# A change to a kernel

A Trainium2 kernel in raw Bass. Each change is traced through the code before it is run; then its result is given, and at the end why.

## The inputs

From the reference program:

~~~python
D_MODEL = 1024
BATCH = 1
SEQ = 256
DEPTH = 2
CHUNK = 64
Q_BLOCK = 128
EPS = 1e-6
A_HEADS = 4
A_QK_DIM = 32
A_V_DIM = 64
B_HEADS = 6
B_DIM = 64
CONV_WIDTH = 4
C_HEADS = 6
C_Q_LORA = 192
C_KV_LORA = 128
C_NOPE = 64
C_ROPE = 32
C_V_DIM = 64
ROPE_THETA = 10000.0
D_MIX = A_HEADS * A_V_DIM + B_HEADS * B_DIM + C_HEADS * C_V_DIM
IN_SIZES = (A_HEADS * A_QK_DIM, A_HEADS * A_QK_DIM, A_HEADS * A_QK_DIM, A_HEADS * A_QK_DIM, A_HEADS * A_V_DIM,
            B_HEADS * B_DIM, B_HEADS * B_DIM, B_HEADS * B_DIM, B_HEADS * B_DIM, B_HEADS, B_HEADS,
            C_Q_LORA, C_KV_LORA, C_ROPE)
IN_WIDTH = sum(IN_SIZES)
D_FF = 3584
N_EXPERTS = 8
TOP_K = 2
EXPERT_BLOCK = 256
kernel_name = "hybrid_hymba_diff_mlstm_mla_moe_block"
~~~

The reference program's inputs, by name, type and shape:

~~~text
x: float32 [1, 256, 1024]
c: float32 [1, 1024]
positions: int32 [1, 256]
w_ada: float32 [2, 2, 1024, 3072]
b_ada: float32 [2, 2, 3072]
g_norm: float32 [2, 4, 1024]
w_in: float32 [2, 1024, 2668]
w_out: float32 [2, 1024, 1024]
lam_q1: float32 [2, 32]
lam_k1: float32 [2, 32]
lam_q2: float32 [2, 32]
lam_k2: float32 [2, 32]
g_diff: float32 [2, 64]
w_conv: float32 [2, 4, 768]
b_conv: float32 [2, 768]
b_igate: float32 [2, 6]
b_fgate: float32 [2, 6]
g_mlstm: float32 [2, 384]
g_q_lat: float32 [2, 192]
g_kv_lat: float32 [2, 128]
w_uq: float32 [2, 192, 576]
w_ukv: float32 [2, 128, 768]
w_gate_d: float32 [1, 1024, 3584]
w_up_d: float32 [1, 1024, 3584]
w_down_d: float32 [1, 3584, 1024]
w_router: float32 [1, 1024, 8]
b_router: float32 [1, 8]
w_gate_e: float32 [1, 8, 1024, 3584]
w_up_e: float32 [1, 8, 1024, 3584]
w_down_e: float32 [1, 8, 3584, 1024]
~~~

## The kernel

This version passes the check below. Parts that the changes do not touch are left out, as marked.

~~~python
from contextlib import ExitStack
import numpy as np
import concourse.bass as bass
from concourse import mybir
F32 = mybir.dt.float32
F32R = mybir.dt.float32r
I32 = mybir.dt.int32
U32 = mybir.dt.uint32
ALU = mybir.AluOpType
ACT = mybir.ActivationFunctionType
AX = mybir.AxisListType
P = 128
T, D, L = 256, 1024, 2
TB = T // P
KD = D // P
CHUNK, EPS = 64, 1e-6
AH, AQ, AV = 4, 32, 64
BH, BD, CW = 6, 64, 4
CH, CQL, CKV, CN, CR, CV = 6, 192, 128, 64, 32, 64
FF, NE = 3584, 8
NEG = -1.0e30
# ... lines 22 to 24 left out
LAM0 = [0.8 - 0.6 * float(np.exp(-0.3 * l)) for l in range(L)]
SC_A, SC_B, SC_C = AQ ** -0.5, BD ** -0.5, (CN + CR) ** -0.5
ARENA = 23808
SLOTS, SW = 7, 256
FT = FF // P
STAGES = FT // 2
EARLY = SLOTS - D // SW
USES = 3 * STAGES
SPLITS = 5
PARTS = SPLITS * 2 * (D // P) * SW + 4 * T
NVAR = (32, 64, 128, 160, 192, 256)
# ... lines 36 to 42 stand in the diff
PI_2 = float(np.float32(np.floor((TWO_PI - PI_1) * 2 ** 22) / 2 ** 22))
PI_3 = float(np.float32(TWO_PI - PI_1 - PI_2))
PI_LOW = 3.1415925
def const_table():
    t = np.zeros((P, C_END), np.float32)
    i = np.arange(P)
# ... lines 49 to 56 stand in the diff
    for m in range(CR // 2):
        t[CN + CR // 2 + m, C_ROT + m] = -1.0
        t[CN + m, C_ROT + CR // 2 + m] = 1.0
    f = (10000.0 ** (-np.arange(0, CR, 2) / CR)).astype(np.float32)
    t[CN:CN + CR, C_FREQ] = np.concatenate([f, f])
    return t
PT_GN, PT_WC, PT_BC, PT_BADA, PT_C, PT_GML, PT_GKV, PT_GQ, PT_GD, PT_BG, PT_LAM, PT_RB, PT_WR, PT_END = np.cumsum(
    [0, 64, 48, 12, 96, 8, 6, 2, 4, 2, 4, 8, NE, KD * 32]).tolist()
def pack_params(inputs):
    t = np.zeros((P, PT_END), np.float32)
# ... lines 67 to 76 left out
    for l in range(L):
# ... lines 78 to 81 left out
        t[0:BH, PT_BG + 2 * l] = inputs["b_igate"][l]
        t[0:BH, PT_BG + 2 * l + 1] = inputs["b_fgate"][l]
        for i, name in enumerate(("lam_q1", "lam_q2", "lam_k1", "lam_k2")):
            t[0:AQ, PT_LAM + i * L + l] = inputs[name][l]
# ... lines 86 to 88 left out
def weight_uses():
# ... lines 90 to 94 left out
    def mixer(l):
# ... lines 96 to 103 left out
    mixer(0)
# ... lines 105 to 111 left out
    mixer(1)
# ... lines 113 to 121 left out
def pack_weights(inputs):
# ... lines 123 to 138 left out
    return np.concatenate(parts).reshape(1, -1)
def pack_experts(inputs):
    uses = expert_uses()
    out = np.empty((NE, len(uses), P, KD * SW), np.float32)
    tall = {k: inputs[f"w_{k}_e"][0].reshape(NE, KD, P, STAGES, SW) for k in ("gate", "up")}
    flat = inputs["w_down_e"][0].reshape(NE, STAGES, 2, P, D)
    for i, (kind, s, *half) in enumerate(uses):
        if kind == "down":
            out[:, i].reshape(NE, P, 2, D)[...] = flat[:, s].transpose(0, 2, 1, 3)
        else:
            for g, name in enumerate(("gate", "up")):
                k = slice(half[0] * KD // 2, (half[0] + 1) * KD // 2)
                out[:, i].reshape(NE, P, KD // 2, 2, SW)[:, :, :, g] = tall[name][:, k, :, s].transpose(0, 2, 1, 3)
    return out.reshape(NE * len(uses) * P, KD * SW)
W_IN_ORDER = [(COL_LAT, 256), (COL_LAT + 256, LATW - 256), (COL_Q, 256), (COL_Q + 256, 256), (COL_VA, 256),
# ... lines 154 to 156 left out
ADA_MIXER = [[(0, 2), (1, 0), (1, 1), (1, 2)], [None, (3, 0), (3, 1), (3, 2)]]
ADA_NORM = [None, (2, 0), (2, 2), None]
ADA_DENSE = (2, 1)
ADA_ORDER = ADA_START + ADA_MIXER[0] + [ADA_NORM[1], ADA_DENSE, ADA_NORM[2]] + ADA_MIXER[1] + [ADA_NORM[3]]
ROW_SLOT = {x: i % 2 for i, x in enumerate(x for x in ADA_ORDER if x)}
assert len(ROW_SLOT) == 2 * L * 3
# ... lines 163 to 170 stand in the diff
class Ring:
    def __init__(self, names, n):
        self.at = {name: i for i, name in enumerate(names)}
        assert len(self.at) == len(names)
        self.n = n
    def bank(self, name):
# ... lines 177 to 210 left out
def build(nc, ap, out, ypairs):
# ... lines 212 to 219 left out
    SC = Ring([(x, l) for l in range(L) for x in SC_LAYER], 4)
# ... lines 221 to 223 left out
    with ExitStack() as ctx:
        def sb(name, shape, dt=F32):
            return ctx.enter_context(nc.sbuf_tensor(name, shape, dt))
        def ps(name, shape):
            return ctx.enter_context(nc.psum_tensor(name, shape, F32))
        def sem(name):
            return ctx.enter_context(nc.semaphore(name))
        Y = ps("Y", [P, 4, 512])
        PG = ps("PG", [P, 2, 512])
# ... lines 233 to 238 left out
        with nc.sbuf_tensor("ring_parts", [P, SLOTS, KD * SW], F32R) as ring_parts:
            pass
        ring = sb("ring", [P, SLOTS, KD, SW])
        xT = sb("xT", [P, KD, T])
        hT = sb("hT", [P, KD, T])
        with nc.sbuf_tensor("scr_parts", [P, KD * T], F32R) as scr_parts:
            pass
        scr = sb("scr", [P, KD, T])
        with nc.sbuf_tensor("h_parts", [P, 2, KD, T], F32R) as h_parts:
# ... lines 248 to 253 stand in the diff
        ccol = sb("ccol", [P, KD, 32])
        s4 = sb("s4", [P, T])
        with nc.sbuf_tensor("arow_parts", [P, 2 * SW], F32R) as arow_parts:
            pass
        arow = sb("arow", [P, 2, SW])
        meps = sb("meps", [P, TB])
# ... lines 260 to 264 left out
        lam_pr = sb("lam_pr", [AQ, 2, L])
# ... lines 266 to 283 left out
        with nc.sbuf_tensor("parts", [P, ARENA], F32R) as parts:
            pass
# ... lines 286 to 290 left out
        top = {"mixer": 0, "dense": PARTS, "ffn": 0, "route": 0}
        def cut(user, *dims):
            n = int(np.prod(dims))
            a = (ccol_all if user == "route" else arena)[:, top[user]:top[user] + n]
            top[user] += n
            return shaped(a, *dims)
# ... lines 297 to 303 left out
        wuq = cut("mixer", 2, CH * (CN + CR))
        wukv = cut("mixer", CH * (CN + CV))
        qkA = cut("mixer", 4, T)
        va = cut("mixer", TB, AH * AV)
        lat_at = top["mixer"]
        lat = cut("mixer", TB, LATW)
        latn = cut("mixer", TB, 352)
        cqT = cut("mixer", T)
        ckT = cut("mixer", T)
        zT = cut("mixer", T)
        qall = cut("mixer", CH, T)
        kall = cut("mixer", CH, T)
        vc = cut("mixer", TB, CH * CV)
        E = cut("mixer", 4, 2 * T)
        aA = cut("mixer", 2, 3 * P)
        aT = cut("mixer", AH, 3 * P)
        conv_at = top["mixer"]
        raw = cut("mixer", 6, T + CW - 1)
        cv = cut("mixer", 6, T)
# ... lines 323 to 329 stand in the diff
        W = shaped(arena[:, conv_at + BH * 3 * P:conv_at + (BH + 2) * 3 * P], 2, 3 * P)
        hb = shaped(E.rearrange("p a b -> p (a b)")[:, 0:TB * BH * BD], TB * BH, BD)
        qks = scr[:, 0:6, :]
        kro = scr[:, 6, :]
        act = cut("dense", 2, T)
        sg = cut("dense", 2, T)
# ... lines 336 to 344 left out
        sel = cut_parts("ffn", TB, PAIRS)
# ... lines 346 to 369 left out
        wide_lo = con[:, C_TRI:C_TRI + 4 * WIDE].rearrange("p (b t) -> p b t", b=4)
# ... lines 371 to 376 left out
        y2 = tok
        ring_at = top["ffn"]
        ring_e = [ring[:, (n_before + i) % SLOTS, :, :] for i in range(SLOTS)] + [cut("ffn", KD, SW) for _ in range(SLOTS_E - SLOTS)]
        w_lo_e = [ring_parts[:, (n_before + i) % SLOTS, :] for i in range(SLOTS)]
        w_lo_e += [parts[:, ring_at + i * KD * SW:ring_at + (i + 1) * KD * SW] for i in range(SLOTS_E - SLOTS)]
        diag8 = ring_e[SLOTS][:, :, 0:P]
# ... lines 383 to 389 stand in the diff
        wc = pt[:, PT_WC:PT_BC].rearrange("p (l j i) -> p l j i", l=L, j=CW)
        bc = pt[:, PT_BC:PT_BADA].rearrange("p (l i) -> p l i", l=L)
        bada = pt[:, PT_BADA:PT_C].rearrange("p (n k) -> p n k", n=2 * L)
        craw = pt[:, PT_C:PT_GML]
        gml = pt[:, PT_GML:PT_GKV].rearrange("p (l i) -> p l i", l=L)
        gkv = pt[:, PT_GKV:PT_GQ]
        gq = pt[:, PT_GQ:PT_GD].rearrange("p (l i) -> p l i", l=L)
        gdr = pt[:, PT_GD:PT_BG]
        bg = pt[0:BH, PT_BG:PT_LAM].rearrange("p (l i) -> p l i", l=L)
        lam_in = pt[0:AQ, PT_LAM:PT_RB].rearrange("p (i l) -> p i l", i=4)
        rbias = pt[:, PT_RB:PT_WR]
        wr = pt[:, PT_WR:PT_END].rearrange("p (k e) -> p k e", k=KD)
        con_in = sem("con_in")
        pos_in = sem("pos_in")
        param_in = sem("param_in")
        x_in = sem("x_in")
        wl_in = sem("wl_in")
        landed = [sem(f"landed{i}") for i in range(SLOTS)]
        landed_e = [sem(f"landed_e{i}") for i in range(SLOTS_E)]
        out_read = sem("out_read")
        const_set = sem("const_set")
        pj_full = sem("pj_full")
        pj_free = [sem(f"pj_free{i}") for i in range(2)]
        sc_full = sem("sc_full")
# ... lines 414 to 437 left out
        gates_ready = sem("gates_ready")
# ... lines 439 to 505 left out
        def experts(eng, name, emit, first_variant=128):
            def label(x):
                return f"{name}_{x}"
# ... lines 509 to 522 left out
            for at, n, then in zip([label("tree")] + after, tests, after):
# ... lines 524 to 536 left out
        def gate_up_of(m, u):
            w = SW if m > 32 else P
            if m == P:
                return PG[:, u % 2, 0:w], PG[:, u % 2, w:2 * w], slice(0, P), w
            return PG[0:P // 2, u % 2, 0:w], PG[P // 2:P, u % 2, 0:w], slice(P // 2, P), w
# ... lines 542 to 546 left out
        def units(n):
# ... lines 548 to 572 left out
        def _(sp):
# ... lines 574 to 582 left out
            sp.dma_start(con[:, :], ap["consts"]).then_inc(con_in, 16)
# ... lines 584 to 625 left out
        def _(pe):
# ... lines 627 to 632 left out
            def take_sc(name):
                b = SC.bank(name)
                if SC.before(name):
                    pe.wait_ge(sc_free[b], SC.before(name))
                return sc[b]
# ... lines 638 to 642 left out
            def busy(bank, n):
                for _ in range(n):
                    mm(bank[:, 0:T], ident, con[:, C_IOTA:C_IOTA + T], start=True, stop=True)
# ... lines 646 to 680 left out
            def ada_columns(third):
# ... lines 682 to 685 left out
                for j in range(2):
                    last = nc.tensor.transpose(bank[:, j * P:(j + 1) * P],
                                               arow[:, ROW_SLOT[third], j * P:(j + 1) * P], ident)
# ... lines 689 to 693 left out
            def split_product(out_, w, x, c, first, last):
                c = slice(c, c + P)
                mm(out_, w_hi[w][:, c], x[0], start=first, stop=False, skip_group_check=True)
                mm(out_, w_hi[w][:, c], x[1], start=False, stop=False, skip_group_check=True)
                return mm(out_, w_lo[w][:, c], x[0], start=False, stop=last,
                          skip_group_check=True)
# ... lines 700 to 717 left out
            def mixer(l):
# ... lines 719 to 731 left out
                                  start=(k == 0), stop=(k == KD - 1))
                    return last
                def fm_pair(name, key, n=2):
                    bank = take_pj((name, l))
                    s = slot("in", key)
                    for i in range(n):
# ... lines 738 to 764 stand in the diff
                        busy(bank, 4 if h == 2 else 2)
                    pe.wait_ge(combined, AH * l + h + 1)
                    for i in range(3):
                        last = nc.tensor.transpose(bank[:, i * P:(i + 1) * P], aA[:, h % 2, i * P:(i + 1) * P], ident)
                    last.then_inc(tr_full, 1)
                def pt(u):
# ... lines 771 to 775 left out
                    for j in range(2):
                        for kb in range(b + 1):
                            i = j * (b + 1) + kb
                            last = nc.tensor.transpose(bank[:, i * P:(i + 1) * P],
                                                       E[:, u % 4, j * T + kb * P:j * T + (kb + 1) * P], ident)
                    last.then_inc(tr_full, 1)
                keys = W_IN_ORDER
                s0, s1 = slot("in", keys[0]), slot("in", keys[1])
# ... lines 784 to 788 left out
                fm_pair("a0", keys[2])
                fm_pair("a1", keys[3])
                bank = take_pj(("va", l))
                s = slot("in", keys[4])
# ... lines 793 to 799 left out
                for i in range(2):
                    for b in range(TB):
                        last = nc.tensor.transpose(bank[:, i * T + b * P:i * T + (b + 1) * P],
                                                   latn[:, b, i * P:(i + 1) * P], ident)
                last.then_inc(tr_full, 1)
                bank = take_tr(("lz", l))
                for b in range(TB):
                    nc.tensor.transpose(bank[0:96, b * P:(b + 1) * P], latn[:, b, 256:352], ident)
                    last = nc.tensor.transpose(bank[0:BH, T + b * P:T + (b + 1) * P], lat[:, b, 0:BH], ident)
                last.then_inc(tr_full, 1)
                bank = take_tr(("lf", l))
                for b in range(TB):
                    last = nc.tensor.transpose(bank[0:BH, b * P:(b + 1) * P], lat[:, b, BH:2 * BH], ident)
                last.then_inc(tr_full, 1)
                ada_columns(ADA_MIXER[l][0])
# ... lines 815 to 822 stand in the diff
                for p in range(3):
                    bank = take_pj((f"uq{p}", l))
                    for j in range(2):
                        c = (2 * p + j) * (CN + CR)
                        mm(bank[0:96, j * T:(j + 1) * T], wuq[:, 0, c:c + 96], cqT[:, :], start=True, stop=False)
                        last = mm(bank[0:96, j * T:(j + 1) * T], wuq[0:64, 1, c:c + 96], zT[0:64, :],
                                  start=False, stop=True)
                    last.then_inc(pj_full, 1)
                for p in range(3):
                    bank = take_pj((f"uk{p}", l))
                    for j in range(2):
                        c = (2 * p + j) * (CN + CV)
                        last = mm(bank[0:CN, j * T:(j + 1) * T], wukv[:, c:c + CN], ckT[:, :], start=True, stop=True)
                    last.then_inc(pj_full, 1)
                wv = wukv.rearrange("p (h c) -> p h c", h=CH)[:, :, CN:CN + CV]
                for b in range(TB):
                    bank = take_pj((f"uv{b}", l))
# ... lines 840 to 851 stand in the diff
                pe.wait_ge(*pj_done("uq2", l))
                for i in range(4):
                    bank = take_sc((("rot", i), l))
                    src = qall[CN:CN + CR, 2 * i:2 * i + 2, :].rearrange("p h t -> p (h t)") if i < 3 else zT[CN:CN + CR, :]
                    n = 2 * T if i < 3 else T
                    mm(bank[CN:CN + CR, 0:n], rot, src, start=True, stop=True).then_inc(sc_full, 1)
# ... lines 858 to 860 left out
                fm_pair("ob0", keys[8])
                fm_pair("ob1", keys[9], 1)
# ... lines 863 to 868 left out
                pe.wait_ge(*sc_done("rot", 2, l))
# ... lines 870 to 875 left out
                for b in range(TB):
                    for h in range(AH):
                        o = bank[:, (b * AH + h) * AV:(b * AH + h + 1) * AV]
                        for kb in range(b + 1):
                            last = mm(o, aT[:, h, (b + kb) * P:(b + kb + 1) * P], va[:, kb, h * AV:(h + 1) * AV],
                                      start=(kb == 0), stop=(kb == b))
                last.then_inc(tr_full, 1)
                s0, s1 = slot("in", keys[10]), slot("in", keys[11])
# ... lines 884 to 893 left out
                ada_rows(ADA_MIXER[l][2])
                bank = take_tr(("gt", l))
                pe.wait_ge(gates_ready, l + 1)
                for i, g in enumerate((g_a, g_b)):
                    for b in range(TB):
                        c = (i * TB + b) * BH
# ... lines 900 to 918 stand in the diff
                pe.wait_ge(*pj_done("uv0", l))
                pe.wait_ge(*pj_done("uv1", l))
                for b in range(TB):
                    bank = take_tr((f"co{b}", l))
                    for h in range(CH):
                        for kb in range(b + 1):
                            c = (2 * b + (h % 2) * (b + 1) + kb) * P
                            last = mm(bank[:, h * CV:(h + 1) * CV], PT[:, h // 2, c:c + P],
                                      vc[:, kb, h * CV:(h + 1) * CV], start=(kb == 0), stop=(kb == b))
                    last.then_inc(tr_full, 1)
                pe.wait_ge(*sc_done("s", BH - 2, l))
                pe.wait_ge(*sc_done("s", BH - 1, l))
                pe.wait_ge(*pj_done("vb0", l))
                pe.wait_ge(*pj_done("vb1", l))
                for b in range(TB):
                    bank = take_tr((f"bo{b}", l))
                    for h in range(BH):
                        o = bank[:, h * (BD + 1):(h + 1) * (BD + 1)]
                        for kb in range(b + 1):
                            c = kb * T if kb == b else P
                            last = mm(o, scw[:, h, c:c + P], vbx[:, kb, h, :], start=(kb == 0), stop=(kb == b))
                    last.then_inc(tr_full, 1)
                ada_rows(ADA_MIXER[l][3])
                for i in range(4):
# ... lines 943 to 945 left out
                    for j in range(2):
                        for b in range(TB):
                            f = 2 * i + j
                            last = nc.tensor.transpose(bank[:, j * T + b * P:j * T + (b + 1) * P],
                                                       tok[:, b, f * P:(f + 1) * P], ident)
# ... lines 951 to 956 left out
                for b in range(4):
                    pe.wait_ge(sc_free[b], len([i for i in range(len(SC_LAYER) * (l + 1)) if i % 4 == b]))
# ... lines 959 to 968 left out
            for k in range(KD):
                for b in range(TB):
                    last = nc.tensor.transpose(Yk[:, k, b * P:(b + 1) * P], tok[:, b, k * P:(k + 1) * P], ident)
# ... lines 972 to 979 left out
            mm(bank[:, 0:2 * L], ones[0:AQ, :], lam_pr[:, :, :].rearrange("p a l -> p (a l)"),
               start=True, stop=True).then_inc(tr_full, 1)
            mixer(0)
# ... lines 983 to 998 left out
            mixer(1)
# ... lines 1000 to 1008 left out
            for k in range(KD):
                for b in range(TB):
                    last = nc.tensor.transpose(Y[:, 2 * b + k // 4, (k % 4) * P:(k % 4 + 1) * P],
                                               hT[:, k, b * P:(b + 1) * P], ident)
# ... lines 1013 to 1030 left out
            for k in range(KD):
                f = slice(k * P, (k + 1) * P)
                for b in range(TB):
                    mm(xg_banks[k], htok_hi[:, b, f], sel[:, b, :], start=(b == 0), stop=False)
                    last = mm(xg_banks[k], htok_lo[:, b, f], sel[:, b, :], start=False, stop=(b == TB - 1))
# ... lines 1036 to 1043 left out
            def turn(e, n, u, m):
# ... lines 1045 to 1048 left out
                for f in range(width // P):
                    piece = actK[r, u % 2, f * P:(f + 1) * P]
                    if m == P:
                        last = nc.tensor.transpose(tr[u % 2][:, f * P:(f + 1) * P], piece, ident)
                    else:
                        last = mm(tr[u % 2][:, f * P:(f + 1) * P], piece, ident[r, :], start=True, stop=True)
# ... lines 1055 to 1089 left out
            def expert_wide(e, n):
                banks = [PG[:, 0, :], PG[:, 1, :], tr[0], tr[1]]
                def gate_up_half(s, h):
# ... lines 1093 to 1096 left out
                    for i, bank in enumerate(banks):
                        both = bank[:, 0:2 * n].rearrange("p (v t) -> p v t", v=2)
                        for k in range(KD // 2):
                            last = mm(both, hi[:, k, i // 2, i % 2, :], h_parts[:, :, h * KD // 2 + k, 0:n],
                                      start=(h == 0 and k == 0), stop=False, skip_group_check=True)
                    last.then_inc(hi_used, 1)
                    lo_ready(e, q)
                    for i, bank in enumerate(banks):
                        for k in range(KD // 2):
                            last = mm(bank[:, 0:n], lo[:, k, i // 2, i % 2, :], h_parts[:, 0, h * KD // 2 + k, 0:n],
                                      start=False, stop=(h == 1 and k == KD // 2 - 1), skip_group_check=True)
# ... lines 1108 to 1209 left out
            for b in range(TB):
                for k in range(KD):
                    last = nc.tensor.transpose(xtok_banks[b][k // 4][:, (k % 4) * P:(k % 4 + 1) * P],
                                               xT[:, k, b * P:(b + 1) * P], ident)
# ... lines 1214 to 1220 left out
        def _(act_e):
# ... lines 1222 to 1249 left out
            def mixer(l):
# ... lines 1251 to 1256 left out
                def exps(kind, u):
                    i = u if kind == "a" else 8 + u
                    ae.wait_ge(negmax, 14 * l + i + 1)
                    if kind == "a" and u >= 4:
                        ae.wait_ge(combined, AH * l + (u - 4) // 2 + 1)
                    if kind == "c" and u < 4:
                        ae.wait_ge(combined, AH * l + (u + 4) // 2 + 1)
# ... lines 1264 to 1266 left out
                    bank, keys = sc[SC.bank(name)], (u % 2 + 1) * P
                    for j in range(2):
                        last = run(E[:, i % 4, j * T:j * T + keys], bank[:, j * T:j * T + keys], ACT.Exp,
# ... lines 1270 to 1279 left out
                run(qkA[:, 0:2, :], bank.rearrange("p (a t) -> p a t", a=2), ACT.Copy, scale=SC_A).then_inc(free, 1)
# ... lines 1281 to 1295 left out
                run(g_e[0:BH, :], g_n[0:BH, :], ACT.Exp).then_inc(gate_exp, 1)
                ae.wait_ge(gate_exp, l + 1)
                run(g_e[0:BH, :], g_e[0:BH, :], ACT.Ln, bias=1.0).then_inc(gate_ln, 1)
# ... lines 1299 to 1314 left out
                run(qks, cv, ACT.Silu).then_inc(qks_ready, 1)
# ... lines 1316 to 1338 left out
                for h in range(BH):
                    name = (("w", h), l)
                    bank = sc[SC.bank(name)]
                    ae.wait_ge(sc_full, SC.full(name))
# ... lines 1343 to 1345 left out
                    run(W[:, h % 2, T:T + P], bank[:, T:T + P], ACT.Exp,
                        bias=aK[:, BH + h:BH + h + 1]).then_inc(sc_free[SC.bank(name)], 1)
                ae.wait_ge(*tr_done("bo0", l))
                ae.wait_ge(*tr_done("bo1", l))
                run(sqj[:, 0:2 * BH * BD].rearrange("p (a d) -> p a d", d=BD), hb, ACT.Square).then_inc(hb_sq, 1)
# ... lines 1351 to 1355 left out
            ae.dma_start(posi[CN:CN + CR, :], ap["positions"].to_broadcast([CR, T])).then_inc(pos_in, 16)
# ... lines 1357 to 1365 left out
            run(sin[CN:CN + CR, :], sin[CN:CN + CR, :], ACT.Sin).then_inc(rope_set, 1)
            run(cos[CN:CN + CR, :], cos[CN:CN + CR, :], ACT.Sin).then_inc(rope_set, 1)
# ... lines 1368 to 1373 left out
            mixer(0)
# ... lines 1375 to 1385 left out
            for i in range(2):
                k = slice(i * KD // 2, (i + 1) * KD // 2)
# ... lines 1388 to 1405 left out
            mixer(1)
# ... lines 1407 to 1439 left out
            def expert_whole(e, n):
                for u, s, j, m in units(n):
# ... lines 1442 to 1508 left out
        def _(ve):
            V = nc.vector
            steps = [0]
            def mark(ins):
                ins.then_inc(dve_seq, 1)
                steps[0] += 1
                return ins
            def settle():
                ve.wait_ge(dve_seq, steps[0])
# ... lines 1518 to 1524 left out
            def mean(kind, n):
# ... lines 1526 to 1530 left out
                for b in range(TB):
                    last = V.tensor_scalar(diag[:, b, :], ident, root_[:, b:b + 1], None, ALU.mult)
# ... lines 1533 to 1554 left out
            def ada(third):
# ... lines 1556 to 1560 left out
                m = slice(g * KD, (g + 1) * KD)
# ... lines 1562 to 1570 left out
            def mixer(l):
# ... lines 1572 to 1574 left out
                def negmaxes(kind, *units):
                    for u in units:
                        name = ((kind, u), l)
                        i, keys = (u if kind == "a" else 8 + u), (u % 2 + 1) * P
                        ve.wait_ge(sc_full, SC.full(name))
                        bank = sc[SC.bank(name)].rearrange("p (a t) -> p a t", a=2)
                        V.tensor_reduce(nm[:, i, :], bank[:, :, 0:keys], AX.X, ALU.max, negate=True).then_inc(negmax, 1)
                def combine(h):
# ... lines 1583 to 1589 left out
                    mark(V.tensor_tensor(r, r, lam_v[:, l:l + 1, :].to_broadcast([P, 2, 2]), ALU.mult))
                    settle()
                    for b in range(TB):
                        u, n = 2 * h + b, (b + 1) * P
                        e2 = E[:, u % 4, T:T + n]
                        mark(V.tensor_scalar(e2, e2, rc[:, u, 1:2], None, ALU.mult))
                    settle()
                    for b in range(TB):
                        u, n = 2 * h + b, (b + 1) * P
                        last = V.scalar_tensor_tensor(aA[:, h % 2, b * P:b * P + n], E[:, u % 4, 0:n], rc[:, u, 0:1],
# ... lines 1600 to 1605 stand in the diff
                    ve.wait_ge(*pj_done(f"lat{b}", l))
                V.tensor_scalar(ms[:, MS[("c", l)], 0:4], ss[:, :], EPS, None, ALU.add).then_inc(mean_ready, 1)
                bank, free = pj_item("a1")
                V.tensor_copy(qkA[:, 2:4, :], bank.rearrange("p (a t) -> p a t", a=2)).then_inc(free, 1)
                bank, free = pj_item("va")
                V.tensor_copy(va, bank.rearrange("p (a t) -> p a t", a=2)).then_inc(free, 1)
                r = root(("c", l))
# ... lines 1613 to 1624 left out
                V.tensor_scalar(g_i[0:BH, :], bank[0:BH, T:2 * T], bg[:, l, 0:1], None, ALU.add).then_inc(free, 1)
                bank, free = tr_item("lf", l)
                V.tensor_scalar(g_f[0:BH, :], bank[0:BH, 0:T], bg[:, l, 1:2], None, ALU.add).then_inc(free, 1)
                ve.wait_ge(*tr_done("lf", l))
                V.scalar_tensor_tensor(g_n[0:BH, :], g_f[0:BH, :], -1.0, g_f[0:BH, :], ALU.mult,
# ... lines 1630 to 1632 left out
                for p in range(3):
                    bank, free = pj_item(f"uk{p}")
                    V.tensor_copy(kall[0:CN, 2 * p:2 * p + 2, :],
                                  bank[0:CN, :].rearrange("p (a t) -> p a t", a=2)).then_inc(free, 1)
# ... lines 1637 to 1639 left out
                negmaxes("a", 2, 3)
                ve.wait_ge(gate_ln, l + 1)
                G = slice(0, BH)
                zero = scr[G, 7, :]
                mark(V.scalar_tensor_tensor(g_f[G, :], g_f[G, :], 0.0, g_e[G, :], ALU.min, ALU.subtract))
                settle()
                mark(V.tensor_tensor_scan(g_b[G, :], g_f[G, :], zero, 0.0, ALU.add, ALU.add))
# ... lines 1647 to 1657 stand in the diff
                ve.wait_ge(qcos_ready, 2 * (l + 1))
                R = slice(CN, CN + CR)
                for i in range(4):
                    name = (("rot", i), l)
                    ve.wait_ge(sc_full, SC.full(name))
                    nh = 2 if i < 3 else 1
                    bank = sc[SC.bank(name)][R, 0:nh * T].rearrange("p (a t) -> p a t", a=nh)
                    mark(V.tensor_tensor(bank, bank, sin[R, :].rearrange("p (o t) -> p o t", o=1).to_broadcast([CR, nh, T]),
# ... lines 1666 to 1687 left out
                for b in range(TB):
                    bank, free = pj_item(f"vb{b}")
                    V.tensor_copy(vbx[:, b, :, 0:BD], bank[:, 0:BH * BD].rearrange("p (h d) -> p h d", h=BH)).then_inc(free, 1)
# ... lines 1691 to 1695 left out
                r = root(("a", l))[:, 0:8].rearrange("p (b h o) -> p b h o", b=TB, o=1).to_broadcast([P, TB, AH, AV])
                bank, free = tr_item("ao", l)
                V.tensor_tensor(tok[:, :, 0:AH * AV].rearrange("p b (h d) -> p b h d", h=AH),
                                bank.rearrange("p (b h d) -> p b h d", b=TB, h=AH), r, ALU.mult).then_inc(free, 1)
# ... lines 1700 to 1709 left out
                for h in range(BH):
                    name = (("s", h), l)
                    ve.wait_ge(sc_full, SC.full(name))
# ... lines 1713 to 1717 left out
                for b in range(TB):
                    bank, free = tr_item(f"co{b}", l)
                    r = rc[:, 8:14, :].rearrange("p (q b) j -> p b q j", b=TB)[:, b, :, :]
                    r = r.rearrange("p q (j o) -> p q j o", o=1).to_broadcast([P, 3, 2, CV])
# ... lines 1722 to 1725 left out
                for b in range(TB):
                    bank, free = tr_item(f"bo{b}", l)
                    bank = bank[:, 0:BH * (BD + 1)].rearrange("p (h d) -> p h d", h=BH)
                    bo.append((bank, free))
                    mark(V.tensor_copy(den[:, b * BH:(b + 1) * BH].rearrange("p (h o) -> p h o", o=1),
                                       bank[:, :, BD:BD + 1]))
# ... lines 1732 to 1739 left out
                for b, (bank, free) in enumerate(bo):
                    r = rden[:, b * BH:(b + 1) * BH].rearrange("p (h o) -> p h o", o=1).to_broadcast([P, BH, BD])
                    V.tensor_tensor(hb[:, b * BH:(b + 1) * BH, :], bank[:, :, 0:BD], r, ALU.mult).then_inc(free, 1)
                ve.wait_ge(hb_sq, l + 1)
                mark(V.tensor_reduce(red[:, :], sqj[:, :].rearrange("p (a d) -> p a d", d=BD), AX.X, ALU.add))
                settle()
                V.tensor_scalar(ms[:, MS[("b", l)], 0:12], red[:, :], 1.0 / BD, EPS, ALU.mult, ALU.add).then_inc(mean_ready, 1)
                r = root(("b", l)).rearrange("p (b h o) -> p b h o", b=TB, o=1).to_broadcast([P, TB, BH, BD])
                V.tensor_tensor(tok[:, :, AH * AV:AH * AV + BH * BD].rearrange("p b (h d) -> p b h d", h=BH),
# ... lines 1749 to 1757 left out
                V.tensor_copy(mixT[:, 5, :], bank[:, T:2 * T]).then_inc(free, 1)
                ada(ADA_MIXER[l][3])
            ve.wait_ge(param_in, 16)
            for i in range(2):
                V.tensor_tensor(lam_pr[:, i, :], lam_in[:, i, :], lam_in[:, 2 + i, :], ALU.mult).then_inc(lam_prod, 1)
            for l in range(L):
                mark(V.tensor_scalar(gd[:, l:l + 1], gdr[:, l:l + 1], 1.0 - LAM0[l], None, ALU.mult))
                mark(V.memset(lam_v[:, l, 0:1], 1.0))
            ve.wait_ge(con_in, 16)
            ve.wait_ge(pos_in, 16)
            R = slice(CN, CN + CR)
            ang, k_f, k_i = E[R, 0, 0:T], E[R, 1, 0:T], E[R, 2, 0:T].bitcast(I32)
            s_, c_, w_ = sin[R, :], cos[R, :], E[R, 3, 0:T]
            mark(V.tensor_copy(ang, posi[R, :]))
            settle()
            mark(V.tensor_scalar(ang, ang, con[R, C_FREQ:C_FREQ + 1], None, ALU.mult))
            settle()
            mark(V.tensor_scalar(k_i, ang, 1.0 / TWO_PI, None, ALU.mult))
# ... lines 1776 to 1787 left out
            mark(V.tensor_scalar(c_, ang, np.pi / 2, None, ALU.add))
# ... lines 1789 to 1799 left out
            for l in range(L):
                mark(V.tensor_tensor(lam_v[:, l, 1:2], lam_e[:, 1, l:l + 1], lam_e[:, 0, l:l + 1], ALU.subtract))
# ... lines 1802 to 1805 left out
            mixer(0)
            post(0)
            pre(1)
            def split(d):
                ve.wait_ge(split_hi, d + 1)
                V.tensor_tensor(w_lo[d % SPLITS],
                                ring[:, slot_of[slot_of_dense(d)], :, :].rearrange("p k c -> p (k c)"),
                                w_hi[d % SPLITS].bitcast(F32), ALU.subtract).then_inc(split_lo, 1)
            for i in range(2):
                k = slice(i * KD // 2, (i + 1) * KD // 2)
                ve.wait_ge(h_hi_ready, i + 1)
                V.tensor_tensor(h_lo[:, k, :], hT[:, k, :], h_hi[:, k, :].bitcast(F32), ALU.subtract).then_inc(h_lo_ready, 1)
            for d in range(3):
                split(d)
            for t in range(FT):
# ... lines 1821 to 1827 left out
                V.tensor_tensor(act_lo[:, t % 2, :], act[:, t % 2, :], act_hi[:, t % 2, :].bitcast(F32),
                                ALU.subtract).then_inc(act_ready, 1)
# ... lines 1830 to 1835 left out
            mixer(1)
# ... lines 1837 to 1842 left out
            V.tensor_tensor(lg, bank[:, 0:TB * NE].rearrange("p (b e) -> p b e", b=TB),
                            rbias.rearrange("p (o e) -> p o e", o=1).to_broadcast([P, TB, NE]), ALU.add).then_inc(free, 1)
# ... lines 1845 to 1850 left out
            V.tensor_tensor(gt2[:, :, 0:1], mx8[:, :, 1:2], mx8[:, :, 0:1], ALU.subtract).then_inc(gap_ready, 1)
# ... lines 1852 to 1859 left out
            for q in range(4):
                o = slice((q % 2) * 512, (q % 2 + 1) * 512)
                ve.wait_ge(htok_ready, q + 1)
                V.tensor_tensor(htok_lo[:, q // 2, o], Y[:, q, :], htok_hi[:, q // 2, o].bitcast(F32),
                                ALU.subtract).then_inc(hlo_ready, 1)
# ... lines 1865 to 1869 left out
            mark(V.tensor_tensor(upto, upto, total, ALU.subtract))
            settle()
            mark(V.tensor_tensor(pos, bank[:, 0:TB * NE].rearrange("p (b e) -> p b e", b=TB),
                                 upto.rearrange("p (o e) -> p o e", o=1).to_broadcast([P, TB, NE]), ALU.add))
# ... lines 1874 to 1876 left out
            for b in range(TB):
                mark(V.tensor_tensor(ohp[:, b, :, :], oh[:, b, :, :],
                                     pos[:, b, :].rearrange("p (o e) -> p o e", o=1).to_broadcast([P, 2, NE]), ALU.mult))
# ... lines 1880 to 1882 left out
            for b in range(TB):
                mark(V.tensor_scalar(sel[:, b, :], iota, slot[:, 2 * b:2 * b + 1], None, ALU.is_equal))
            settle()
            for b in range(TB):
                V.scalar_tensor_tensor(sel[:, b, :], iota, slot[:, 2 * b + 1:2 * b + 2], sel[:, b, :].bitcast(F32),
# ... lines 1888 to 1907 left out
            def weights_lo(e, q):
                ve.wait_ge(conv_hi, e * USES + q + 1)
                V.tensor_tensor(w_lo_e[q % SLOTS_E], ring_e[q % SLOTS_E].rearrange("p k c -> p (k c)"),
                                w_hi_e[q % HI].bitcast(F32), ALU.subtract).then_inc(conv_lo, 1)
            def turned_lo(e, n, u, m):
# ... lines 1913 to 1915 left out
                V.tensor_tensor(at_lo[:, u % 2, :, 0:m], turned_of(m, u), at_hi[:, u % 2, :, 0:m].bitcast(F32),
                                ALU.subtract).then_inc(at_ready, 2 // len(blocks(n)))
# ... lines 1918 to 1922 left out
            def expert_whole(e, n):
                for u, s, j, m in units(n):
# ... lines 1925 to 1928 left out
            def expert_wide(e, n):
# ... lines 1930 to 1932 left out
                V.tensor_tensor(h_parts[:, 1, :, 0:n], xe[:, :, 0:n], h_parts[:, 0, :, 0:n].bitcast(F32),
                                ALU.subtract).then_inc(x_split, 2)
                def gated_wide(s):
# ... lines 1936 to 1945 left out
                    V.tensor_tensor(at_lo[:, s % 2, :, :], wide_act[:, :, 0:P], at_hi[:, s % 2, :, :].bitcast(F32),
                                    ALU.subtract).then_inc(at_ready, 2)
# ... lines 1948 to 1963 left out
            def expert_split(e, n):
# ... lines 1965 to 1969 left out
                for i, j, m in bl:
                    V.tensor_tensor(x_lo[j], xe[:, :, j * P:(j + 1) * P], x_hi[j].bitcast(F32),
                                    ALU.subtract).then_inc(x_split, 2 // len(bl))
# ... lines 1973 to 1997 left out
            def halves(banks):
                return [(banks[i], slice(i * 512, (i + 1) * 512)) for i in range(2)]
# ... lines 2000 to 2020 left out
        def _(po):
            G = nc.gpsimd
            def roots(name, n):
                G.tensor_tensor(rs[:, MS[name], 0:n], ms[:, MS[name], 0:n], half[:, 0:n], ALU.pow).then_inc(rstd_ready, 1)
            def norm_roots(kind, n):
                po.wait_ge(*tr_done(kind, n, "total"))
                G.tensor_tensor(root_[:, :], meps[:, :], half[:, 0:TB], ALU.pow).then_inc(rstd_ready, 1)
            def update(n):
                for k in range(KD // 2):
                    po.wait_ge(upd_ready, KD * n + k + 1)
                    G.tensor_tensor(xT[:, k, :], xT[:, k, :], scr[:, k, :], ALU.add).then_inc(x_upd, 1)
            def mixer(l):
                for b in range(TB):
                    po.wait_ge(*pj_done(f"lat{b}", l))
                G.tensor_copy(latn[:, :, 320:352], lat[:, :, LATW - CR:LATW]).then_inc(kr_ready, 1)
# ... lines 2036 to 2038 left out
                R = slice(CN, CN + CR)
# ... lines 2040 to 2044 left out
                G.tensor_tensor(qcos[R, 0:CH, :], qall[R, :, :], cs.to_broadcast([CR, CH, T]), ALU.mult).then_inc(qcos_ready, 1)
                G.tensor_tensor(qcos[R, CH, :], zT[R, :], cos[R, :], ALU.mult).then_inc(qcos_ready, 1)
                po.wait_ge(*sc_done("rot", 3, l))
                po.wait_ge(qcos_ready, 2 * (l + 1))
                G.tensor_copy(kall[R, :, :], kro[R, :].rearrange("p (o t) -> p o t", o=1).to_broadcast([CR, CH, T])).then_inc(rope_done, 1)
                po.wait_ge(obt_tanh, l + 1)
                po.wait_ge(rope_done, l + 1)
                G.tensor_scalar(obt, obt, 1.0, 0.5, ALU.add, ALU.mult).then_inc(obt_ready, 1)
# ... lines 2053 to 2056 left out
            G.memset(ones[:, :], 1.0).then_inc(const_set, 1)
            G.memset(half[:, :], -0.5).then_inc(const_set, 1)
            G.memset(ccol[:, :, :], 0.0).then_inc(const_set, 1)
            po.wait_ge(const_set, 3)
            for l in range(L):
                norm_roots("pre", 2 * l)
                mixer(l)
# ... lines 2064 to 2070 left out
            G.memset(xs[:, KD * PAIRS:], 0.0).then_inc(pad_zero, 1)
# ... lines 2072 to 2074 left out
            with po.Fori(0, NE) as e:
# ... lines 2076 to 2078 left out
                G.tensor_copy(xe[:, :, :], src[:, :, 0:T]).then_inc(xe_ready, 1)
            po.wait_ge(down_done, FT * NE + FT)
            for k in range(KD):
                G.tensor_scalar(diag8[:, k, :], ident, gg[:, 3, k:k + 1], None, ALU.mult).then_inc(diag8_ready, 1)
# ... lines 2083 to 2088 left out
            for b in range(TB):
                po.wait_ge(msq_ready, b + 1)
                G.tensor_tensor(rstd[:, b:b + 1], msq[:, b:b + 1], half[:, 0:1], ALU.pow).then_inc(end_rstd, 1)
_INS = ["x", "positions", "w_uq", "w_ukv"]
def kernel(**inputs):
# ... lines 2094 to 2098 left out
    arranged = {name: np.asarray(a) for name, a in inputs.items()}
    for name in _INS + list(laid):
        a = laid[name]() if name in laid else np.ascontiguousarray(inputs[name])
# ... lines 2102 to 2108 left out
~~~

## The check

Each version is built for the chip and then run in the instruction-level simulator with its race detector on. The run must end, and the outputs must be finite and agree with the reference within bounds. A version can fail by a data race, a semaphore race, a deadlock, NaN or inf, wrong values, a read of memory that it has not written, or a refusal by the build. The simulator fills memory that was never written with NaN and refuses most reads of bytes that still belong to an earlier tile.

## Change 1, to the kernel above

~~~diff
--- before.py
+++ after.py
@@ -36,7 +36,7 @@
 HI = 3
 WIDE = 192
 SLOTS_E = 2 * SLOTS
-C_ID, C_TRI, C_CAUS, C_MU, C_MK, C_IOTA, C_ROT, C_FREQ, C_SEL, C_END = 0, 128, 256, 384, 512, 640, 1152, 1184, 1185, 1193
+C_ID, C_TRI, C_CAUS, C_MK, C_IOTA, C_ROT, C_FREQ, C_SEL, C_END = 0, 128, 256, 384, 512, 1024, 1056, 1057, 1065
 PAIRS = 2 * T
 TWO_PI = 2.0 * np.pi
 PI_1 = 6.28125
@@ -49,8 +49,7 @@
     t[:, C_ID:C_ID + P] = np.eye(P)
     t[:, C_TRI:C_TRI + P] = i[:, None] < i[None, :]
     t[:, C_CAUS:C_CAUS + P] = np.where(i[:, None] <= i[None, :], 0.0, NEG)
-    t[:, C_MU:C_MU + P] = i[None, :] < CHUNK
-    t[:, C_MK:C_MK + P] = np.where(i[None, :] < CHUNK, 0.0, NEG)
+    t[:, C_MK:C_MK + P] = np.where((i[:, None] < CHUNK) & (i[None, :] >= CHUNK), NEG, 0.0)
     t[:, C_IOTA:C_IOTA + PAIRS] = np.arange(PAIRS)
     for e in range(NE):
         t[e:P:32, C_SEL + e] = 1.0
@@ -163,8 +162,8 @@
 IN_ITEM = dict(zip(W_IN_ORDER, ["lat1", "lat1", "a0", "a1", "va", "qk0", "qk1", "qk2", "ob0", "ob1", "vb1", "vb1"]))
 PJ_LAYER = ["lat0", "lat1", "a0", "a1", "va", "qk0", "uq0", "uq1", "uq2", "uk0", "uk1", "uk2", "uv0", "uv1",
             "qk1", "qk2", "ob0", "ob1", "vb0", "vb1"]
-SC_LAYER = ([("a", u) for u in range(8)] + [("rot", i) for i in range(4)] + [("c", u) for u in range(6)]
-            + [(k, h) for h in range(BH) for k in ("w", "s")])
+SC_LAYER = ([("a", u) for u in (0, 1, 2, 3, 4, 6, 5, 7)] + [("rot", i) for i in range(4)] + [("c", u) for u in range(6)]
+            + [(k, h + i) for h in range(0, BH, 2) for k in ("w", "s") for i in range(2)])
 TR_LAYER = ["rows0", "lx", "lz", "lf", "cols0", "rows1", "at0", "at1", "cols1", "at2", "at3", "ao",
             *[f"pt{u}" for u in range(6)], "rows2", "gt", "cols2", "co0", "co1", "bo0", "bo1", "rows3",
             "mt0", "mt1", "mt2", "mt3", "cols3"]
@@ -248,6 +247,8 @@
             pass
         tok = sb("tok", [P, TB, D])
         mixT = sb("mixT", [P, KD, T])
+        with nc.sbuf_tensor("con_parts", [P, C_END], F32R) as con_parts:
+            pass
         con = sb("con", [P, C_END])
         ones = sb("ones", [P, P])
         pt = sb("pt", [P, PT_END])
@@ -323,7 +324,8 @@
         PT = cut("mixer", CH // 2, 6 * P)
         vbx = cut("mixer", TB, BH, BD + 1)
         sqj = cut("mixer", 3 * T)
-        g_i, g_f, g_n, g_e, g_a, g_m, g_b = (cut("mixer", T) for _ in range(7))
+        g_i, g_f, g_n, g_e, g_a, g_b = (cut("mixer", T) for _ in range(6))
+        g_m = cut("mixer", T + P)
         obt = shaped(arena[:, lat_at:lat_at + 3 * T], 3, T)
         qcos = shaped(PT.rearrange("p a b -> p (a b)")[:, 0:(CH + 1) * T], CH + 1, T)
         scw = shaped(arena[:, conv_at:conv_at + BH * 3 * P], BH, 3 * P)
@@ -383,7 +385,7 @@
         assert max(top.values()) <= ARENA and top["route"] <= KD * 32, top
         ident = con[:, C_ID:C_ID + P]
         tri = con[:, C_TRI:C_TRI + P]
-        caus = con[:, C_CAUS:C_CAUS + P]
+        ident_r, caus_r, chunk_r = (con_parts[:, c:c + P] for c in (C_ID, C_CAUS, C_MK))
         iota = con[:, C_IOTA:C_IOTA + PAIRS]
         strip_sum = con[:, C_SEL:C_SEL + NE]
         gn = pt[:, PT_GN:PT_WC].rearrange("p (l s k) -> p l s k", l=L, s=4)
@@ -738,27 +740,28 @@
                         last = fm(bank[:, i * T:(i + 1) * T], s, i * P, P)
                     last.then_inc(pj_full, 1)
                     return last
-                def a_unit(h, b):
-                    u = 2 * h + b
-                    bank = take_sc((("a", u), l))
-                    keys = (b + 1) * P
-                    r = slice(AQ * h, AQ * (h + 1))
+                def chunk_mask(bank, b):
+                    both = bank.rearrange("p (j t) -> p j t", j=2)[:, :, b * P:(b + 1) * P]
+                    return mm(both, ident_r, chunk_r.rearrange("p (o t) -> p o t", o=1).to_broadcast([P, 2, P]),
+                              start=False, stop=True, skip_group_check=True)
+                def a_units(*units):
+                    banks = [take_sc((("a", 2 * h + b), l)) for h, b in units]
                     for j in range(2):
-                        mm(bank[:, j * T:j * T + keys], qkA[r, j, b * P:(b + 1) * P], qkA[r, 2 + j, 0:keys],
-                           start=True, stop=False)
-                        last = mm(bank[:, j * T + b * P:j * T + keys], con[AQ * h:AQ * h + 1, C_MU:C_MU + P],
-                                  con[AQ * h:AQ * h + 1, C_MK:C_MK + P], start=False, stop=True)
-                    last.then_inc(sc_full, 1)
+                        for bank, (h, b) in zip(banks, units):
+                            keys = (b + 1) * P
+                            r = slice(AQ * h, AQ * (h + 1))
+                            mm(bank[:, j * T:j * T + keys], qkA[r, j, b * P:(b + 1) * P], qkA[r, 2 + j, 0:keys],
+                               start=True, stop=False, skip_group_check=True)
+                    for bank, (h, b) in zip(banks, units):
+                        chunk_mask(bank, b).then_inc(sc_full, 1)
                 def c_unit(u):
                     p, b = u // 2, u % 2
                     bank = take_sc((("c", u), l))
                     keys = (b + 1) * P
                     for j in range(2):
                         mm(bank[:, j * T:j * T + keys], qall[0:CN + CR, 2 * p + j, b * P:(b + 1) * P],
-                           kall[0:CN + CR, 2 * p + j, 0:keys], start=True, stop=False)
-                        last = mm(bank[:, j * T + b * P:j * T + keys], con[0:1, C_MU:C_MU + P],
-                                  con[0:1, C_MK:C_MK + P], start=False, stop=True)
-                    last.then_inc(sc_full, 1)
+                           kall[0:CN + CR, 2 * p + j, 0:keys], start=True, stop=False, skip_group_check=True)
+                    chunk_mask(bank, b).then_inc(sc_full, 1)
                 def at(h):
                     bank = take_tr((f"at{h}", l))
                     if h >= 2:
@@ -815,8 +818,8 @@
                 fm_pair("qk0", keys[5])
                 pe.wait_ge(*pj_done("a0", l))
                 pe.wait_ge(*pj_done("a1", l))
-                a_unit(0, 0)
-                a_unit(0, 1)
+                a_units((0, 0))
+                a_units((0, 1))
                 pe.wait_ge(*tr_done("lx", l))
                 pe.wait_ge(*tr_done("lz", l))
                 pe.wait_ge(wl_in, 48 * (l + 1))
@@ -840,12 +843,11 @@
                     last = mm(bank[:, 0:CH * CV].rearrange("p (h c) -> p h c", h=CH), ckT[:, b * P:(b + 1) * P], wv,
                               start=True, stop=True)
                     last.then_inc(pj_full, 1)
-                a_unit(1, 0)
-                a_unit(1, 1)
+                a_units((1, 0))
+                a_units((1, 1))
                 fm_pair("qk1", keys[6])
-                for h in range(2, AH):
-                    for b in range(TB):
-                        a_unit(h, b)
+                for b in range(TB):
+                    a_units((2, b), (3, b))
                 fm_pair("qk2", keys[7])
                 rot = con[CN:CN + CR, C_ROT:C_ROT + CR]
                 pe.wait_ge(*pj_done("uq1", l))
@@ -900,19 +902,22 @@
                         last = nc.tensor.transpose(bank[:, c:c + BH], g[0:BH, b * P:(b + 1) * P], ident[0:BH, 0:BH])
                 last.then_inc(tr_full, 1)
                 pe.wait_ge(qks_ready, l + 1)
-                for h in range(BH):
-                    bank = take_sc((("w", h), l))
-                    sel = ident[0:BH, h:h + 1].to_broadcast([BH, P])
-                    mm(bank[:, 0:T], sel, g_m[0:BH, :], start=True, stop=False, skip_group_check=True)
-                    mm(bank[:, T:T + P], sel, g_m[0:BH, P:T], start=False, stop=False, skip_group_check=True)
-                    mm(bank[:, 0:P], ident, caus, start=False, stop=False, skip_group_check=True)
-                    mm(bank[:, T:T + P], ident, caus, start=False, stop=True,
-                       skip_group_check=True).then_inc(sc_full, 1)
-                    bank = take_sc((("s", h), l))
-                    r = slice(BD * (h % 2), BD * (h % 2) + BD)
-                    mm(bank[:, 0:T], qks[r, 3 + h // 2, 0:P], qks[r, h // 2, :], start=True, stop=True)
-                    mm(bank[:, T:T + P], qks[r, 3 + h // 2, P:T], qks[r, h // 2, P:T],
-                       start=True, stop=True).then_inc(sc_full, 1)
+                for h0 in range(0, BH, 2):
+                    for h in (h0, h0 + 1):
+                        bank = take_sc((("w", h), l))
+                        sel = ident[:, h:h + 1].to_broadcast([P, P])
+                        mm(bank[:, 0:T + P], sel, g_m, start=True, stop=False, skip_group_check=True)
+                        diagonal = bank.rearrange("p (j t) -> p j t", j=2)[:, :, 0:P]
+                        mm(diagonal, ident_r, caus_r.rearrange("p (o t) -> p o t", o=1).to_broadcast([P, 2, P]),
+                           start=False, stop=True, skip_group_check=True).then_inc(sc_full, 1)
+                    banks = [take_sc((("s", h), l)) for h in (h0, h0 + 1)]
+                    for kb in range(TB):
+                        for bank, h in zip(banks, (h0, h0 + 1)):
+                            r = slice(BD * (h % 2), BD * (h % 2) + BD)
+                            last = mm(bank[:, kb * T:T + kb * P], qks[r, 3 + h // 2, kb * P:(kb + 1) * P],
+                                      qks[r, h // 2, kb * P:T], start=True, stop=True)
+                            if kb == TB - 1:
+                                last.then_inc(sc_full, 1)
                 ada_columns(ADA_MIXER[l][2])
                 pe.wait_ge(*tr_done("pt4", l))
                 pe.wait_ge(*tr_done("pt5", l))
@@ -1600,6 +1605,7 @@
                                                       E[:, u % 4, T:T + n], ALU.mult, ALU.add)
                     last.then_inc(combined, 1)
                 mark(V.memset(raw[:, :, 0:CW - 1], 0.0))
+                mark(V.memset(g_m, 0.0))
                 mark(V.memset(vbx[:, :, :, BD:BD + 1].rearrange("p b h o -> p (b h) o"), 1.0))
                 mark(V.memset(scr[:, 7, :], 0.0))
                 for b in range(TB):
@@ -1647,11 +1653,13 @@
                 settle()
                 mark(V.tensor_tensor(g_a[G, :], g_i[G, :], g_b[G, :], ALU.subtract))
                 settle()
-                mark(V.tensor_tensor_scan(g_m[G, :], g_a[G, :], zero, 0.0, ALU.max, ALU.max))
+                mark(V.tensor_tensor_scan(g_m[G, 0:T], g_a[G, :], zero, 0.0, ALU.max, ALU.max))
                 settle()
-                mark(V.scalar_tensor_tensor(g_b[G, :], g_b[G, :], -1.0, g_m[G, :], ALU.mult, ALU.subtract))
+                mark(V.scalar_tensor_tensor(g_b[G, :], g_b[G, :], -1.0, g_m[G, 0:T], ALU.mult, ALU.subtract))
                 settle()
-                V.tensor_scalar(g_m[G, :], g_m[G, :], -1.0, None, ALU.mult).then_inc(gates_ready, 1)
+                mark(V.tensor_scalar(g_m[G, T:T + P], g_m[G, P:T], -1.0, None, ALU.mult))
+                settle()
+                V.tensor_scalar(g_m[G, 0:T], g_m[G, 0:T], -1.0, None, ALU.mult).then_inc(gates_ready, 1)
                 negmaxes("a", 4, 5, 6, 7)
                 combine(0)
                 combine(1)
~~~

### Trace

1. The diff, in order:
   - The constant layout drops `C_MU`; `C_MK` is now 384..511, `C_IOTA` 512..1023, `C_ROT` 1024, `C_FREQ` 1056, `C_SEL` 1057, `C_END` 1065. The `C_MK` block holds the full chunk mask.
   - `SC_LAYER` reorders the `a` units and groups `w`, `s` in pairs; this touches the four `sc` banks, `sc_full` and `sc_free`.
   - `con_parts` is an F32R name over `con`; `ident_r`, `caus_r`, `chunk_r` replace `caus`.
   - `g_m` grows from T to T+P columns.
   - `a_unit` becomes `a_units`, `c_unit` changes, and both end in `chunk_mask`.
   - The call sites of `a_unit` change.
   - The `w` and `s` matmuls are paired and reshaped.
   - Vector gains a memset of `g_m` and a write of `g_m[G, T:T+P]`.

2. Constants. `t[:, C_IOTA:C_IOTA + PAIRS]` fills 512..1023 and ROT starts at 1024: no overlap. `wide_lo` covers 128..895, the same range as before, and so takes part of iota (now from 512, formerly from 640). The printed readers of iota on Vector build `sel` before the expert loop. The mask has rows below 64 and columns from 64 at NEG, and with `ident_r` as stationary operand out[i, t] = mask[i, t], which is the orientation needed. The layout holds.

3. Who writes the bytes read as `con_parts`? The `with` block is left at once and `con` with the same shape and 4-byte elements follows, so both names have one address. `sp.dma_start(con[:, :], ap["consts"]).then_inc(con_in, 16)` writes them. Transposes through `ident` already precede the first `a_units` on PE. Zero and one survive a reduced format, and NEG stays near -1e30. Whether the build demands an F32R-typed writer is not stated by the Trainium skill; nothing printed refuses it.

4. Space for `g_m`. Mixer columns: 1152+768+1024+512 = 3456; `lat` 2*364 = 728 and `latn` 704 give 4888; three T give 5656; `qall`, `kall`, `vc` give 9496; E 11544; `aA`, `aT` 13848; `raw` 1554 and `cv` 1536 give 16938; PT 19242; `vbx` 20022; `sqj` 20790; six T plus 384 give 22710. ARENA is 23808, so 1098 columns (4392 bytes) remain. It fits.

5. `g_m` content. The stationary operand is `ident[:, h:h + 1]` over 128 rows, so rows 6..127 of `g_m` are multiplied by zero and must be finite. `V.memset(g_m, 0.0)` covers all rows and is marked; a later `settle()` precedes the scan into `g_m[G, 0:T]`. The tail is written from `g_m[G, P:T]`, settled, and then 0:T is negated with `gates_ready`. PE waits `gates_ready, l + 1`. Could the layer-1 memset race with the layer-0 `w` reads? Vector waited for every layer-0 `s` through `sc_full`, and PE completes matmuls in program order, so those reads are over. Closed.

6. Ring order. Positions for `a`: 0,1,2,3,4,6,5,7, so unit 6 is position 5 (bank 1) and unit 5 position 6 (bank 2). `a_units((2,0),(3,0))` takes units 4 and 6, then (2,1),(3,1) takes 5 and 7: same order. Vector's `negmaxes("a", 4, 5, 6, 7)` waits 7 of this layer for unit 5, then 6 for unit 6, already met. The new banks need only units 0 to 3 freed, whose exps do not wait on `combined`. Rot items reuse banks 0..3 after units 4, 6, 5, 7. No cycle appears.

7. Pairs of `w`, `s`. Base position 18: w0 bank 2, w1 bank 3, s0 bank 0, s1 bank 1, w2 bank 2. ACT frees w banks; `s` is consumed through Vector. PE can issue s0, s1 after w0, w1 without needing w2. The order matches `SC_LAYER`, so no new cycle is visible.

8. The `w` matmuls. `mm(bank[:, 0:T + P], sel, g_m, start=True, ...)` sets bits on columns 0..383. The `caus_r` matmul, start=False, addresses 0..127 and 256..383; every bit is set, so it adds. Values: 256..383 receive the tail, equal to `g_m` 128..255. Correct.

9. The `s` matmuls. kb=0 writes columns 0..255, kb=1 writes 256..383 from query columns 128..255. Both have start=True. The second clears the first's bits, but not its data, and nothing accumulates afterward. h even and odd use different rows and different banks, so different row tiles never meet in one bank. Closed.

10. `a_units`, unit (0,0): bank columns 0..511, fp32, 2048 bytes, one PSUM bank. The trips are:
   - j=0 matmul writes 0..127, start=True, and sets those bits.
   - j=1 matmul writes 256..383, also `start=True, stop=False`.
   - `chunk_mask` writes 0..127 and 256..383 with `start=False`.
   Does the j=1 start spare the bits of j=0? The Trainium skill's PSUM page says that a first matmul clears the bits of the whole 2 KiB bank over the quadrants it writes. Each matmul writes 128 partitions, hence all four quadrants. After j=1 the bits of 0..127 are clear and those of 256..383 set.

11. Consequence: the mask adds on 256..383 and overwrites on 0..127. The j=0 scores in the diagonal block become 0 or NEG. The removed code issued the mask of j=0 before the start of j=1, so its accumulation was complete by then. `skip_group_check=True` stands on both matmuls, so the group check does not examine them; it alters no bits.

12. Middle and last trips. Unit (2,1) with (3,1): for each bank j=0 writes 0..255, j=1 writes 256..511 and clears, then the mask goes to 128..255 and 384..511. Columns 0..127 keep their scores, 128..255 become mask only. `c_unit(5)` has the same two starts before one mask, so head 4 of C loses its diagonal scores. Every `a` unit and every `c` unit, in both layers, is affected.

13. Is the result finite? Row maxima are 0 or real scores, each row has allowed keys, exponents are at most 1, and sums are positive. No NaN arises. Softmax over the diagonal block becomes uniform for the first map of every A head and for half of the C heads. For queries 0..127 this is the whole softmax.

14. Weighing. Space, names, ring order, gates and the `w`, `s` banks close. The lost j=0 scores are certain on every schedule, raise no error, and feed `ao` and `co` into the residual. The remaining doubt is a builder rule on the F32R view and how loose the bounds are. The forecast is finite but wrong values.

Verdict before the run: it gives wrong values (chance of passing: 11 in 100).

### Result

The version read memory that it had not written, or went out of bounds.

~~~text
RuntimeError: Attempt to read data for sbuf tensor con_parts (id: 15) accessed memory that's potentially conflicting with
  - con (line 225, 
~~~

## Trying a fix

The message, cut after "(line 225,", says that a read through `con_parts` met bytes belonging to `con`. The two names share an address, but `sp.dma_start(con[:, :], ap["consts"])` writes only through `con`; nothing writes through `con_parts`. The added line `ident_r, caus_r, chunk_r = (con_parts[...])` set it off, and `chunk_mask` likely reads first. Plain `con` must stay readable for `ident`, so a repair has to supply F32R copies with an F32R writer. Retargeting the DMA would only reverse the conflict. The Trainium skill's DMA page also counts an F32R destination as a cast. Vector therefore copies the three blocks into spare mixer columns named through `parts`. Steps 10 to 12 found a second fault: the j=1 start clears j=0's bits, so only j=0 may start.

~~~diff
--- before.py
+++ after.py
@@ -248,6 +248,4 @@
         tok = sb("tok", [P, TB, D])
         mixT = sb("mixT", [P, KD, T])
-        with nc.sbuf_tensor("con_parts", [P, C_END], F32R) as con_parts:
-            pass
         con = sb("con", [P, C_END])
         ones = sb("ones", [P, P])
@@ -327,4 +325,6 @@
         g_i, g_f, g_n, g_e, g_a, g_b = (cut("mixer", T) for _ in range(6))
         g_m = cut("mixer", T + P)
+        mask_at = top["mixer"]
+        cut("mixer", 3 * P)
         obt = shaped(arena[:, lat_at:lat_at + 3 * T], 3, T)
         qcos = shaped(PT.rearrange("p a b -> p (a b)")[:, 0:(CH + 1) * T], CH + 1, T)
@@ -386,5 +386,5 @@
         ident = con[:, C_ID:C_ID + P]
         tri = con[:, C_TRI:C_TRI + P]
-        ident_r, caus_r, chunk_r = (con_parts[:, c:c + P] for c in (C_ID, C_CAUS, C_MK))
+        ident_r, caus_r, chunk_r = (parts[:, c:c + P] for c in range(mask_at, mask_at + 3 * P, P))
         iota = con[:, C_IOTA:C_IOTA + PAIRS]
         strip_sum = con[:, C_SEL:C_SEL + NE]
@@ -752,5 +752,5 @@
                             r = slice(AQ * h, AQ * (h + 1))
                             mm(bank[:, j * T:j * T + keys], qkA[r, j, b * P:(b + 1) * P], qkA[r, 2 + j, 0:keys],
-                               start=True, stop=False, skip_group_check=True)
+                               start=(j == 0), stop=False, skip_group_check=True)
                     for bank, (h, b) in zip(banks, units):
                         chunk_mask(bank, b).then_inc(sc_full, 1)
@@ -761,5 +761,5 @@
                     for j in range(2):
                         mm(bank[:, j * T:j * T + keys], qall[0:CN + CR, 2 * p + j, b * P:(b + 1) * P],
-                           kall[0:CN + CR, 2 * p + j, 0:keys], start=True, stop=False, skip_group_check=True)
+                           kall[0:CN + CR, 2 * p + j, 0:keys], start=(j == 0), stop=False, skip_group_check=True)
                     chunk_mask(bank, b).then_inc(sc_full, 1)
                 def at(h):
@@ -1607,4 +1607,7 @@
                 mark(V.memset(raw[:, :, 0:CW - 1], 0.0))
                 mark(V.memset(g_m, 0.0))
+                for dst, c in ((ident_r, C_ID), (caus_r, C_CAUS), (chunk_r, C_MK)):
+                    mark(V.tensor_copy(dst, con[:, c:c + P]))
+                settle()
                 mark(V.memset(vbx[:, :, :, BD:BD + 1].rearrange("p b h o -> p (b h) o"), 1.0))
                 mark(V.memset(scr[:, 7, :], 0.0))
~~~

The copies are written and read through `parts`, after `con_in`, and settled before the `a1` evacuation that PE awaits. The mixer top becomes 22710 + 384 = 23094, below 23808. With `start=(j == 0)`, j=1 overwrites columns whose bits were just cleared, and the mask adds to both halves. The copies overlap dense `act` and `sg`, so each layer rewrites them; reuse ordering in left-out lines is the main risk, with the build's treatment of broadcast F32R operands next. Chance of passing: 77 in 100.

The patched version passed the check.

The pass confirms that masks written and read through `parts` are accepted; no hunk was tested alone, and no chip run was made. The patch cures both faults, giving up 384 arena columns. Correction: "The copies overlap dense `act` and `sg`" is false. By the printed cuts those end at 22528, below 22710, so they do not require the rewrite per layer; whether a dense cut in the left-out lines 336 to 344 does is not printed. "has to supply F32R copies" is too strong: masks read through `con` were another course.

## Why change 1 failed

The deciding rule comes from the check's own text: most reads of bytes that still belong to an earlier tile are refused, and the message shows that two names at one address count as two tiles. Before the change the mask matmuls read `con`, the name that the DMA writes.

For this fault alone only the checker objects: a chip has no names, and the DMA's identity, zeros and masks lie at the address read.

The second fault is separate and would harm a chip. By the rule cited in step 10 a start clears the bits of the whole bank in the quadrants written, so when one mask is added after both halves of a bank, the second half may not bring a start of its own. The older code was safe because each half's mask was added before the next start.

The trace in hindsight. Step 3 went wrong. It asked the right question, "Who writes the bytes read as `con_parts`?", found only a write under `con`, and closed with "nothing printed refuses it". The check's text refuses it. The kernel already respects that rule: `w_lo_e`, a view of `ring_parts` and `parts`, and `h_parts[:, 1, ...]` are written by Vector under those F32R names, and where fp32 is needed from such bytes it uses `w_hi[d % SPLITS].bitcast(F32)` rather than the fp32 name.

Steps 10 to 12 describe a real fault in the failing version, absent from the patched version, but it came second: the run stopped at a read of `con_parts` before any output was compared. Step 14 called the F32R view a remaining doubt about a builder rule; it was a refusal in the simulator. Step 14 also counted names among the points that close, and that was false. The verdict of wrong values missed the kind of failure for that reason.

The bank numbers in steps 6 and 7 hold for layer 0 only: a layer has 30 entries, so layer 1 starts two banks on. The order argument survives.

To carry over. When a change adds a second tensor name over an existing buffer, find, for each read, the write under that very name that last filled its bytes; for most reads a write under the other name at the same address does not satisfy this checker.
